# Two-layer transformer with stick-breaking, banded and latent attention and squared-ReLU feed-forward

A Trainium2 kernel in Tile, and a series of changes to it. Each change is traced through the code, then its result is given.

For each of two layers the kernel projects the normalised activations to queries, keys, values and latents, runs three kinds of attention, merges the heads through an output projection and applies a feed-forward block in eight parts. In `mm3` each operand comes as a high and a low F32R part, so one product becomes three accumulating matmuls in PSUM. In `mix`, generator streams of projections advance in proportion to their weights while attention units are pushed between their steps. The output of a unit is traced after the next unit's scores have been traced, or in the closing `drain`. The queries, and the keys and values of the `sb` and `a` units, pass through DRAM tiles in `self.scr`, and recorded dependencies together with the slot counts of each tag order all engines.

## The inputs

The reference program's inputs, by name, type and shape:

~~~text
x_prompt: float32 [1, 1024, 1024]
x_sample: float32 [1, 64, 1024]
cache_a_k: float32 [2, 1, 256, 4, 64]
cache_a_v: float32 [2, 1, 256, 4, 64]
cache_mla_ckv: float32 [2, 1, 256, 256]
cache_mla_krope: float32 [2, 1, 256, 64]
cache_sb_k: float32 [2, 1, 256, 4, 64]
cache_sb_v: float32 [2, 1, 256, 4, 64]
g_mix: float32 [2, 1024]
w_in: float32 [2, 1024, 2112]
g_cq: float32 [2, 256]
g_ckv: float32 [2, 256]
w_uq: float32 [2, 256, 4, 192]
w_ukv: float32 [2, 256, 4, 256]
a_rel_bias: float32 [2, 4, 192]
g_out_a: float32 [2, 256]
g_out_mla: float32 [2, 512]
g_out_sb: float32 [2, 256]
w_out: float32 [2, 1024, 1024]
g_ffn: float32 [2, 1024]
w_up: float32 [2, 1024, 4096]
w_down: float32 [2, 4096, 1024]
g_final: float32 [1024]
~~~

## The kernel

This version passes the check below. Parts that the changes do not touch are left out, as marked.

~~~python
from contextlib import ExitStack
import numpy as np
import concourse.bass as bass
import concourse.tile as tile
from concourse import mybir
F32 = mybir.dt.float32
F32R = mybir.dt.float32r
BF16 = mybir.dt.bfloat16
AF = mybir.ActivationFunctionType
ALU = mybir.AluOpType
AX = mybir.AxisListType
PSUM = bass.MemoryType.PSUM
DRAM = bass.MemoryType.DRAM
DEPTH = 2
TP = 1024
TS = 64
T = TP + TS
PAST = 256
KT = TP + PAST + TS
NT = 9
NKT = 11
CH = [(0, 384), (384, 384), (768, 320)]
KCH = [(0, 448), (448, 448), (896, 448)]
CW = 384
WSLOT = 1024
EPS = 1e-6
N_SB = 17
NEG = -1e30
LN2 = 0.6931471805599453
MLA_SCALE = 192 ** -0.5
G_MIX, G_FFN, G_OUT, G_FIN, G_CQ, G_CKV, G_END = 0, 16, 32, 48, 56, 60, 64
C_ID, C_SBB, C_END = 0, 128, 256
B_U1, B_U2, B_NEG, B_END = 0, 128, 256, 320
def rope_tables():
    inv = (10000.0 ** (-np.arange(32) / 32)).astype(np.float32)
    pos = np.concatenate([np.arange(TP), PAST + np.arange(TS)]).astype(np.float32)
    ang = (pos[:, None] * inv[None]).astype(np.float32).astype(np.float64)
    return np.cos(ang).astype(np.float32), np.sin(ang).astype(np.float32)
def constants():
    c, b = np.zeros((128, C_END), np.float32), np.zeros((128, B_END), np.float32)
# ... lines 41 to 44 left out
    b[0, B_NEG:B_NEG + 64] = NEG
    causal = i[None, :] < i[:, None]
    c[:, C_SBB:C_SBB + 128] = np.where(causal, NEG, 200.0)
    cos, sin = rope_tables()
    cf = np.concatenate([cos.T] * 4, 0)
    sf = np.concatenate([-sin.T, sin.T] * 2, 0)
    kf = np.concatenate([cf[:64], sf[:64]], 0)
    return c, b, np.ascontiguousarray(np.stack([cf, sf], 1)), kf
def at(H, j, k, o, n):
    c = min(o // CW, 2)
    return H[c][:, j, k, o - c * CW:o - c * CW + n]
class Kern:
    def __init__(self, tc, a):
        self.tc, self.nc, self.a = tc, tc.nc, a
    def pool(self, es, name, bufs=1, space=None, side="left"):
        kw = {} if space is None else dict(space=space)
        if space is not DRAM:
            kw["reuse_waits"] = "tile"
        if space is None:
            kw["side"] = side
        return es.enter_context(self.tc.tile_pool(name=name, bufs=bufs, **kw))
    def dma(self, out, in_):
        if in_.dtype == F32R:
            out, in_ = out.bitcast(F32), in_.bitcast(F32)
        return self.nc.sync.dma_start(out=out, in_=in_)
    def tt(self, out, a, b, op, eng=None):
        (eng or self.nc.vector).tensor_tensor(out, a, b, op=op)
    def lo(self, out, x, hi, eng=None):
        self.tt(out, x, hi.bitcast(F32), ALU.subtract, eng)
    def weight(self, src, kt, m, pool=None):
        w = (pool or self.wp).tile([128, 2, WSLOT], F32R, name="w", tag="w")[:, :, :kt * m]
        w = w.rearrange("p j (k m) -> p j k m", k=kt)
        raw = self.wr[0].tile([128, WSLOT], F32, name="wraw", tag=self.wr[1])[:, :kt * m]
        raw = raw.rearrange("p (k m) -> p k m", k=kt)
        self.dma(raw, src)
        self.nc.scalar.copy(w[:, 0], raw)
        self.lo(w[:, 1], raw, w[:, 0], self.weng)
        return w[:, 0], w[:, 1]
    def rstd(self, out, ss, D, p=128):
        nc = self.nc
        m = self.nt.tile([128, CW], F32, name="nm", tag="nsq", bufs=2)[:p, :ss.shape[-1]]
        nc.scalar.activation(out, ss, AF.Ln, scale=2.0 ** -40 / D, bias=self.cb[:p, 0:1])
        nc.scalar.activation(out, out, AF.Exp, scale=-0.5, bias=self.cb[:p, 1:2])
        nc.scalar.activation(m, ss, AF.Identity, scale=-0.5 / D, bias=self.cb[:p, 2:3])
        self.tt(m, m, out, ALU.mult)
        self.tt(m, m, out, ALU.mult)
        nc.vector.scalar_tensor_tensor(out, m, 1.5, out, op0=ALU.add, op1=ALU.mult)
    def squares(self, srcs, n, np=None):
        nc = self.nc
        pool, bufs = (np, 3) if np else (self.nt, 2)
        new = lambda tag, bufs: pool.tile([128, CW], F32, name=tag, tag=tag, bufs=bufs)[:, :n]
        accs, engs = {}, {}
        for k, x in enumerate(srcs):
            e = int(np is not None and k % 3 == 2)
            if e not in accs:
                accs[e] = new(f"nacc{e}", 2 if np else 1)
                nc.scalar.activation(accs[e], x, AF.Square)
            else:
                sq = new("nsq", bufs)
                nc.scalar.activation(sq, x, AF.Square)
                self.tt(accs[e], accs[e], sq, ALU.add, nc.gpsimd if e else None)
        if 1 in accs:
            self.tt(accs[0], accs[0], accs[1], ALU.add)
        sh = pool.tile([128, 2, CW], F32R, name="nsh", tag="nsh", bufs=2 if np else 1)[:, :, :n]
        nc.vector.tensor_copy(sh[:, 0], accs[0])
        self.lo(sh[:, 1], accs[0], sh[:, 0])
        return sh
    def rfeat(self, out, sh, D, mm, ones=None):
        n = sh.shape[-1]
        ps = mm.tile([128, 512], F32, name="mm", tag="mm")[:, :n]
        for j in range(2):
            self.nc.tensor.matmul(ps, self.ones if ones is None else ones, sh[:, j], start=j == 0, stop=j == 1)
        self.rstd(out, ps, D)
    def prep(self, x, gcol, H, mm, np, rT=None):
        nc = self.nc
        rs = []
        for c, (o, n) in enumerate(CH):
            for k in range(8):
# ... lines 123 to 125 left out
                nc.vector.scalar_tensor_tensor(lo, x[:, k, o:o + n], g, hi.bitcast(F32),
                                               op0=ALU.mult, op1=ALU.subtract)
            sh = self.squares([x[:, k, o:o + n] for k in range(8)], n, np)
            r = self.rp.tile([128, CW], F32, name="r", tag="r")
            self.rfeat(r[:, :n], sh, 1024, mm)
            rs.append(r)
            if rT is not None:
                ps = mm.tile([128, 512], F32, name="mm", tag="mm")[:, :6]
                nc.vector.memset(ps, 1.0)
                for i in range(3):
                    w = min(128, n - 128 * i)
                    for j in range(2):
                        nc.tensor.matmul(ps[:w, 2 * i:2 * i + 2], sh[:, j, 128 * i:128 * i + w], self.ones[:, 0:2],
                                         start=j == 0, stop=j == 1)
                self.rstd(rT[:, 6 * c:6 * c + 6], ps, 1024)
        return rs
    def norm_split(self, srcs, n, D, gcol, mm, hi, lo, done=None):
        nc = self.nc
        r = self.nt.tile([128, CW], F32, name="nr", tag="nr")[:, :n]
        self.rfeat(r, self.squares(srcs, n), D, mm)
        for k, x in enumerate(srcs):
            h = self.nt.tile([128, CW], F32, name="nh", tag="nsq", bufs=2)[:, :n]
            nc.vector.scalar_tensor_tensor(h, x, self.gains[:, gcol + k:gcol + k + 1], r, op0=ALU.mult, op1=ALU.mult)
            if hi:
                nc.scalar.copy(hi(k), h)
                self.lo(lo(k), h, hi(k))
            if done:
                done(k, h)
    def mm3(self, ps, whi, wlo, rhs, nk, n, first=True, last=True):
        nc = self.nc
        for k in range(nk):
            nc.tensor.matmul(ps, whi(k), rhs(0, k), start=first and k == 0, stop=False)
            nc.tensor.matmul(ps, whi(k), rhs(1, k), start=False, stop=False)
            nc.tensor.matmul(ps, wlo(k), rhs(0, k), start=False, stop=last and k == nk - 1)
    def phase1(self, l):
        nc, a = self.nc, self.a
        with ExitStack() as e0:
            self.open_attn(e0)
            self.wr = self.pt, "PT"
            self.queue = []
            self.weng = nc.gpsimd
            with ExitStack() as e1:
                self.stg = self.pool(e1, "stg", 2, side="right")
                for g in (self.ft_tile(l, "kc", 0), self.values(l, "sb"), self.ft_tile(l, "qc", 0)):
                    list(g)
                self.cached_values(l)
                ft = lambda name, t: (3, self.ft_tile(l, name, t))
                one = [ft("kc", 1), ft("qc", 1), (3, self.krope(l)), ft("ka", 0), ft("qa", 0), (6, self.values(l, "a")),
                       ft("ka", 1), ft("qa", 1)]
                two = [(6, self.latent(l, "cq")), (6, self.latent(l, "ckv"))]
                two += [(1, self.mla_queries(l, g)) for g in range(5)]
                units = [("sb", h, g) for h in range(4) for g in (4, 0, 1, 2, 3)]
                self.mix(l, units[:N_SB], one, two)
            self.p3 = self.pool(e0, "p3", 1, side="right")
            band = [("a", h, g) for h in range(4) for g in (4, 0, 1, 2, 3)]
            self.mix(l, units[N_SB:] + band[:5], [(1, self.mla_load(l)), (4, self.mla_pair(l, 0))])
            mla = [("mla", h, g) for g in (4, 0, 1, 2, 3) for h in (0, 1)]
            self.mix(l, [u for p in zip(mla, band[5:15]) for u in p])
            self.mix(l, band[15:], [(4, self.mla_pair(l, 1))])
            self.mix(l, [("mla", h, g) for g in (0, 1, 2, 4, 3) for h in (2, 3)])
            self.drain(l)
        self.weng = nc.vector
    def mix(self, l, units, *streams):
        tot = [sum(w for w, _ in st) for st in streams]
        gens = [(c for _, g in st for c in g) for st in streams]
        done = [0.0] * len(streams)
        pushed = 0
        live = set(range(len(streams)))
        while live:
            i = min(live, key=lambda i: done[i] / tot[i])
            c = next(gens[i], None)
            if c is None:
                live.remove(i)
                continue
            done[i] += c
            while pushed < len(units) * min(1, sum(done) / sum(tot)):
                self.push(l, units[pushed])
                pushed += 1
        for u in units[pushed:]:
            self.push(l, u)
    def push(self, l, u):
        st = self.scores(l, *u)
        self.drain(l)
        self.queue.append((u, st))
    def drain(self, l):
        while self.queue:
            u, st = self.queue.pop(0)
            self.output(l, *u, *st)
    def values(self, l, grp):
        ws = [self.weight(self.a["w_v" + grp][l, :, 4 * i:4 * i + 4], 4, 256) for i in range(2)]
        for i in range(NT):
            self.value_tile(l, grp, i, lambda j, k: ws[k // 4][j][:, k % 4])
            yield 0.67
    def cols(self, t):
        return (t * 128, 128) if t < 8 else (TP, TS)
    def value_tile(self, l, grp, i, w):
        nc, a = self.nc, self.a
        o, n = self.cols(i)
        ps = self.mm.tile([128, 512], F32, name="mm", tag="mm")
# ... lines 225 to 239 left out
    def vraw(self):
        return self.stg.tile([128, CW], F32, name="vraw", tag="raw")[:, :256]
    def value_split(self, grp, raw, j, n):
        nc = self.nc
        sp = self.stg.tile([128, 2 * CW], F32R, name="vsp", tag="split")[:, :512]
        sp = sp.rearrange("p (h l d) -> p h l d", h=4, l=2)
        r = raw[:n].rearrange("p (h d) -> p h d", h=4)
        nc.gpsimd.tensor_scalar(sp[:n, :, 0], r, 1.0, 0.0, op0=ALU.mult, op1=ALU.add)
        self.lo(sp[:n, :, 1], r, sp[:n, :, 0])
        self.dma(self.scr["v" + grp][:n, :, j], sp[:n].rearrange("p h l d -> p h (l d)"))
    def cached_values(self, l):
        a = self.a
        for grp in ("sb", "a"):
            for t in range(2):
                raw = self.vraw()
                self.dma(raw, a["c_v" + grp][l, t * 128:t * 128 + 128])
                if grp == "a":
                    lo = 64 if t == 0 else 0
                    self.dma(a["s_av"][l, t * 128 + lo - 64:t * 128 + 64], raw[lo:128])
                self.value_split(grp, raw, 8 + t, 128)
    def krope(self, l):
        nc, a = self.nc, self.a
        hi, lo = self.weight(a["w_kr"][l], 8, 128)
        for (o, n), r in zip(CH, self.rmix):
            ps = self.proj(hi, lo, o, n)
            cs = self.stg.tile([128, CW], F32, name="cs", tag="raw")[:, :n]
            self.dma(cs, a["rope_k"][:, o:o + n])
            y = self.stg.tile([128, CW], F32, name="ky", tag="raw")[:, :n]
# ... lines 268 to 275 left out
            sp = self.stg.tile([128, 2, CW], F32R, name="split", tag="split")[:, 0, :n]
# ... lines 277 to 281 left out
        raw = self.stg.tile([128, CW], F32, name="raw", tag="raw")[:, :PAST]
        sp = self.stg.tile([128, 2, CW], F32R, name="split", tag="split")[:, 0, :PAST]
# ... lines 284 to 286 left out
    def stack(self, sp, y):
        self.nc.scalar.copy(sp[0:64], y[0:64])
        self.lo(sp[64:128], y[0:64], sp[0:64])
    def Hx(self, j, k, o, n):
        return at(self.H, j, k, o, n)
    def proj(self, hi, lo, o, n):
        ps = self.mm.tile([128, 512], F32, name="mm", tag="mm")[:, :n]
        self.mm3(ps, lambda k: hi[:, k], lambda k: lo[:, k], lambda j, k: self.Hx(j, k, o, n), 8, n)
        return ps
    def ft_tile(self, l, name, t):
# ... lines 297 to 300 left out
        for (o, n), r in zip(CH, self.rmix):
            ps = self.proj(hi, lo, o, n)
            raw = self.stg.tile([128, CW], F32, name="raw", tag="raw")[:, :n]
            sp = self.stg.tile([128, 2, CW], F32R, name="split", tag="split")
# ... lines 305 to 331 left out
        if name[0] == "k":
            raw = self.stg.tile([128, CW], F32, name="raw", tag="raw")[:, :PAST]
            sp = self.stg.tile([128, 2, CW], F32R, name="split", tag="split")[:, :, :PAST]
# ... lines 335 to 340 left out
    def latent(self, l, name):
# ... lines 342 to 344 left out
        for (o, n), r in zip(CH, self.rmix):
            x = self.cp.tile([128, 2, CW], F32, name="lat", tag="P")
# ... lines 347 to 349 left out
            sp = [self.stg.tile([128, 2, CW], F32R, name="lsp", tag="split") for _ in range(2)]
            def done(k, h):
                dst = self.scr[name][:, k]
                if name == "cq":
                    self.dma(dst[:, :, o:o + n], sp[k][:, :, :n])
                    return
                self.dma(dst[:, :, o:o + m], sp[k][:, :, :m])
                self.dma(a["p_ckv"][l, k, :, o:o + m], h[:, :m])
                if m < n:
                    self.dma(dst[:, :, TP + PAST:], sp[k][:, :, m:n])
                    self.dma(a["s_ckv"][l, k], h[:, m:n])
# ... lines 361 to 363 left out
            yield 2
    def open_attn(self, es):
        self.kp = self.pool(es, "kp", 2, side="right")
        self.vp = self.pool(es, "vp", 2, side="right")
        self.qp = self.pool(es, "qp", 3, side="right")
        self.sp = self.pool(es, "sp", 2, side="right")
        self.cp = self.pool(es, "cp", 4, side="right")
        self.pt = self.pool(es, "pt", 4, side="right")
        self.sm = self.pool(es, "sm", 4, side="right")
        self.op = self.pool(es, "op", 1, side="right")
        self.ps_s = self.pool(es, "ps_s", 5, PSUM)
        self.mm = self.pool(es, "mm", 3, PSUM)
        self.KV = {}
    def head_kv(self, kind, h):
        if (kind, h) in self.KV:
            return self.KV[kind, h]
        s = {"sb": "c", "a": "a"}[kind]
        K = self.kp.tile([128, KT], F32R, name="K", tag="K")
        V = self.vp.tile([128, NKT, 128], F32R, name="V", tag="V")
        for j in range(2):
            self.dma(K[64 * j:64 * j + 64], self.scr["k" + s][64 * h:64 * h + 64, j])
        self.dma(V[:, 0:10], self.scr["v" + kind][:, h, 0:10])
        self.dma(V[0:64, 10], self.scr["v" + kind][0:64, h, 10])
        self.KV[kind, h] = K, V
        return K, V
    def load_q(self, name, h, t0, n, Q=None):
        if Q is None:
            Q = self.qp.tile([128, 2, 256], F32R, name="Q", tag="Q")
        for j in range(2):
            self.dma(Q[64 * j:64 * j + 64, :, :n], self.scr[name][64 * h:64 * h + 64, :, t0:t0 + n])
        return Q
    def scores(self, l, kind, h, g):
        nc = self.nc
        if g < 4:
            t0, tn = 256 * g, 256
            tiles = []
            for qi in range(2):
                i = 2 * g + qi
                j0 = max(0, i - 4) if kind == "a" else 0
                tiles.append((qi * 128, 128, [(j, j * 128, 128) for j in range(j0, i + 1)], i))
        else:
            t0, tn = TP, TS
            tiles = [(0, 64, [(8, TP, 128), (9, TP + 128, 128), (10, TP + 256, 64)], 8)]
        if kind == "mla":
            K, V = self.mla_kv[h]
            qq = self.sp.tile([128, 2, 2, 256], F32R, name="qq", tag="s")
            Q = self.load_q("qr", h, t0, tn, qq[:, 1])
            qn = qq[:, 0]
            self.dma(qn[:, :, :tn], self.scr["qn"][:, h, :, t0:t0 + tn])
        else:
            K, V = self.head_kv(kind, h)
            Q = self.load_q({"sb": "qc", "a": "qa"}[kind], h, t0, tn)
        P = []
        for qo, m, blocks, i in tiles:
            W = sum(b[2] for b in blocks)
            c0 = blocks[0][1]
            np = 1 if W <= 512 else 2
            pw = W // np
            S = [self.ps_s.tile([128, 512], F32, name="S", tag="S") for _ in range(np)]
            sts = []
            if kind == "mla":
                Kn, Kr = K
                sts += [(qn[:, 0, qo:qo + m], Kn[:, 0]), (qn[:, 0, qo:qo + m], Kn[:, 1]),
                        (qn[:, 1, qo:qo + m], Kn[:, 0])]
                K2 = Kr
            else:
                K2 = K
            sts += [(Q[:, j, qo:qo + m], K2) for j in range(2)]
            masks = []
            if kind != "sb" and i < 8:
                masks.append((B_U1, S[-1][:, pw - 64:pw]))
                if kind == "a" and i >= 4:
                    masks.append((B_U2, S[0][:, 0:64]))
            for si, (st, mv) in enumerate(sts):
                last = si == len(sts) - 1
                if last:
                    for u, mo in masks:
                        nc.tensor.matmul(mo, self.cbf[:, u:u + 128],
                                         self.cbf[:, B_NEG:B_NEG + 64], start=False, stop=False)
                for p in range(np):
                    nc.tensor.matmul(S[p][:m, :pw], st, mv[:, c0 + p * pw:c0 + p * pw + pw], start=si == 0, stop=last)
            S = [s[:m, :pw] for s in S]
            P.append(self.stick(S, m, W, i) if kind == "sb" else self.softmax(S, m, W, i, kind, l, h))
        return tiles, P, V, t0, tn
    def output(self, l, kind, h, g, tiles, P, V, t0, tn):
        nc = self.nc
        items = {}
        for ti, (qo, m, blocks, i) in enumerate(tiles):
            for bi, (j, c, w) in enumerate(blocks):
                items.setdefault((j, w), []).append((ti, bi))
        order = sorted(items, key=lambda jw: (-len(items[jw]), jw[0]))
        packs, cur, cw = [], [], 0
        for jw in order:
            w = sum(tiles[ti][1] for ti, _ in items[jw])
            if cw + w > 512 or (cur and cur[0][0][1] != jw[1]):
                packs.append(cur)
                cur, cw = [], 0
            cur.append((jw, cw, w))
            cw += w
        packs.append(cur)
        O = self.mm.tile([128, 512], F32, name="O", tag="mm")
        total = sum(len(p) for p in packs)
        done = 0
        for pack in packs:
            kw = pack[0][0][1]
            width = sum(x[2] for x in pack)
            tp = self.ps_s.tile([128, 512], F32, name="Tp", tag="S")
            for (j, w), c, n in pack:
                cc = c
                for ti, bi in items[j, w]:
                    m = tiles[ti][1]
                    nc.tensor.transpose(tp[:w, cc:cc + m], P[ti][:, bi * 128:bi * 128 + w],
                                        self.cst[:m, C_ID:C_ID + m])
                    cc += m
            pt = self.pt.tile([128, 2, 512], F32R, name="PT", tag="PT")
            nc.scalar.copy(pt[:kw, 0, :width], tp[:kw, :width])
            nc.vector.scalar_tensor_tensor(pt[:kw, 1, :width], tp[:kw, :width], 1.0, pt[:kw, 0, :width].bitcast(F32),
                                           op0=ALU.min, op1=ALU.subtract)
            for (j, w), c, n in pack:
                qo = tiles[items[j, w][0][0]][0]
                first, last = done == 0, done == total - 1
                out = O[:, qo:qo + n]
                if kind == "mla":
                    seq = [(V(0, j, w), 0), (V(0, j, w), 1), (V(1, j, w), 0)]
                else:
                    seq = [(V[:w, j], 0), (V[:w, j], 1)]
                for x, (st, pj) in enumerate(seq):
                    nc.tensor.matmul(out, st, pt[:w, pj, c:c + n], start=first and x == 0,
                                     stop=last and x == len(seq) - 1)
                done += 1
        ob = self.op.tile([128, 256], F32, name="ob", tag="ob")
        oscr = self.scr["o"]
        if kind == "mla":
            r0, r1, k = 0, 128, 2 + h
            nc.scalar.copy(ob[:, :tn], O[:, :tn])
        else:
            k = h // 2 + (6 if kind == "sb" else 0)
            r0 = 64 * (kind == "a")
            r1 = r0 + 64
            oh = self.op.tile([128, 256], F32, name="oh", tag="oh")
            nc.scalar.copy(oh[r0:r1, :tn], O[64 - r0:128 - r0, :tn])
            self.tt(ob[r0:r1, :tn], O[r0:r1, :tn], oh[r0:r1, :tn], ALU.add)
        w0 = 0 if kind == "mla" else 64 * (h % 2)
        self.dma(oscr[w0:w0 + r1 - r0, k, t0:t0 + tn], ob[r0:r1, :tn])
        acc = self.acc[kind == "mla"][r0:r1, t0:t0 + tn]
        if h == 0:
            nc.scalar.activation(acc, ob[r0:r1, :tn], AF.Square)
        else:
            sq = self.op.tile([128, 256], F32, name="osq", tag="oh")[r0:r1, :tn]
            nc.scalar.activation(sq, ob[r0:r1, :tn], AF.Square)
            self.tt(acc, acc, sq, ALU.add, nc.gpsimd)
    def stick(self, S, m, W, i):
        nc = self.nc
        dw = 128 if i < 8 else 64
        pw = W // len(S)
        Sd = S[-1][:, pw - dw:pw]
        self.tt(Sd, Sd, self.cst[:m, C_SBB:C_SBB + dw], ALU.max)
        e = self.cp.tile([128, 1024], F32, name="e", tag="P")[:m, :W]
        s = self.sp.tile([128, 1024], F32, name="s", tag="s")[:m, :W]
        G = e
        for p, Sp in enumerate(S):
            nc.scalar.activation(e[:, p * pw:p * pw + pw], Sp, AF.Abs)
        nc.scalar.activation(e, e, AF.Exp, scale=-1.0)
        nc.scalar.activation(e, e, AF.Ln, bias=1.0)
        for p, Sp in enumerate(S):
            c = slice(p * pw, p * pw + pw)
            nc.vector.scalar_tensor_tensor(s[:, c], Sp, 0.0, e[:, c], op0=ALU.max, op1=ALU.add)
        nc.vector.tensor_scalar(G[:, W - 1:W], s[:, W - 1:W], -1.0, None, op0=ALU.mult)
        for p in reversed(range(len(S))):
            c0, c1, z = max(p * pw - 1, 0), p * pw + pw - 1, int(p == 0)
            nc.vector.tensor_tensor_scan(G[:, c0:c1][:, ::-1], S[p][:, z:pw][:, ::-1], s[:, c0:c1][:, ::-1],
                                         G[:, c1:c1 + 1], op0=ALU.add, op1=ALU.subtract)
        nc.scalar.activation(G, G, AF.Exp)
        return G
    def band_bias(self, l, h):
        if self.biases.get((l, h)) is None:
            b = self.p3.tile([128, 256], F32, name="bias", tag="bias", bufs=2)
            self.dma(b, self.a["rel"][l, :, h])
            self.nc.vector.tensor_scalar(b, b, self.relc[:, 4 * l + h:4 * l + h + 1], None, op0=ALU.subtract)
            self.biases[l, h] = b
        return self.biases[l, h]
    def softmax(self, S, m, W, i, kind, l, h):
        nc = self.nc
        if kind == "a":
            dw = 128 if i < 8 else 64
            b = min(W, 128 + dw)
            bias = self.band_bias(l, h)
            Sb = S[-1][:, W // len(S) - b:]
            self.tt(Sb, Sb, bias[:m, 128 + dw - b:128 + dw], ALU.add)
        mx = self.sm.tile([128, 6], F32, name="mx", tag="mx")[:m]
        P = self.cp.tile([128, 1024], F32, name="P", tag="P")[:m, :W]
        pw = W // len(S)
        for p, Sp in enumerate(S):
            nc.vector.tensor_reduce(mx[:, p:p + 1], Sp, op=ALU.max, axis=AX.X, negate=True)
        if len(S) == 2:
            self.tt(mx[:, 0:1], mx[:, 0:1], mx[:, 1:2], ALU.min)
        for p, Sp in enumerate(S):
            nc.scalar.activation(P[:, p * pw:p * pw + pw], Sp, AF.Exp, bias=mx[:, 0:1], accum_out=mx[:, 2 + p:3 + p])
        if len(S) == 2:
            self.tt(mx[:, 2:3], mx[:, 2:3], mx[:, 3:4], ALU.add)
        nc.vector.reciprocal(mx[:, 4:5], mx[:, 2:3])
        nc.gpsimd.tensor_scalar(P, P, mx[:, 4:5], 0.0, op0=ALU.mult, op1=ALU.add)
        return P
    def mla_queries(self, l, g):
# ... lines 568 to 571 left out
        cq = self.cp.tile([128, 2, 2, 256], F32R, name="cqc", tag="P")[:, :, :, :n]
        self.dma(cq, self.scr["cq"][:, :, :, o:o + n])
        cy = self.cp.tile([128, 4, 256], F32, name="cy", tag="P")[:, :, :n]
        cs, y = cy[:, 0:2], cy[:, 2:4]
        self.dma(cs, a["rope_q"][:, :, o:o + n])
        def proj(w, i):
            ps = self.mm.tile([128, 512], F32, name="mm", tag="mm")[:, :n]
            self.mm3(ps, lambda k: w[0][:, 2 * i + k], lambda k: w[1][:, 2 * i + k], lambda j, k: cq[:, k, j], 2, n)
            return ps
        sp = self.sp.tile([128, 2, 2, 256], F32R, name="qsp", tag="s")[:, :, :, :n]
# ... lines 582 to 592 left out
        for h2 in range(2):
            sp = self.sp.tile([128, 2, 2, 256], F32R, name="qsp", tag="s")[:, :, :, :n]
# ... lines 595 to 601 left out
    def mla_load(self, l):
        nc, a = self.nc, self.a
        self.ckv = ckv = self.lp.tile([128, 2, 2, KT], F32R, name="ckvn", tag="H")
        self.kr = self.p3.tile([128, KT], F32R, name="krs")
# ... lines 606 to 608 left out
        raw = self.cp.tile([128, 2, 512], F32, name="cckv", tag="P")[:, :, :PAST]
# ... lines 610 to 614 left out
    def mla_pair(self, l, pr):
        nc, ckv = self.nc, self.ckv
        uk, uv = self.weight(self.a["w_uk"][l], 8, 128), self.weight(self.a["w_uv"][l], 4, 256)
        KN = self.lp.tile([128, 2, 2, KT], F32R, name="kn", tag="H")
        V = self.lp.tile([128, 2, NKT, 256], F32R, name="vm", tag="H")
        for hh in range(2):
            h = 2 * pr + hh
            kn = KN[:, hh]
            for o, n in KCH:
                ps = self.mm.tile([128, 512], F32, name="mm", tag="mm")[:, :n]
# ... lines 625 to 631 left out
        for j in range(NKT):
            n = 128 if j < 10 else 64
            o = 128 * j
            ps = self.mm.tile([128, 512], F32, name="mm", tag="mm")[:n, :256]
# ... lines 636 to 643 left out
    def merge(self, l, ex):
        nc, a = self.nc, self.a
        self.x = x = self.pool(ex, "xp", 1).tile([128, 8, T], F32, name="x")
        self.mm = mm = self.pool(ex, "mm3", 8, PSUM)
        with ExitStack() as es:
            OH = self.hpool_tile("oh")
            opl = self.pool(es, "opl", 2, side="right")
            orp = self.pool(es, "orp", 2, side="right")
            for o, n in CH:
                self.dma(x[:, :, o:o + n], (self.scr["x"] if l else a["x"])[:, :, o:o + n])
                for gi, (k0, k1, accs) in enumerate(((6, 8, self.acc[0][0:64]), (0, 2, self.acc[0][64:128]),
                                                     (2, 6, self.acc[1]))):
                    p0, p1 = ((0, 64), (64, 128), (0, 128))[gi]
                    sh = self.nt.tile([128, 2, CW], F32R, name="nsh", tag="nsh")[p0:p1, :, :n]
                    nc.vector.tensor_copy(sh[:, 0], accs[:, o:o + n])
                    self.lo(sh[:, 1], accs[:, o:o + n], sh[:, 0])
                    r = orp.tile([128, CW], F32, name="ro", tag=f"ro{gi}")[:, :n]
                    self.rfeat(r, sh, 128 * (k1 - k0), mm, self.ones[p0:p1])
                    for k in range(k0, k1):
                        ob = opl.tile([128, CW], F32, name="ol", tag="ol", bufs=4)[:, :n]
# ... lines 664 to 666 left out
                        nc.scalar.copy(at(OH, 0, k, o, n), ob)
                        self.lo(at(OH, 1, k, o, n), ob, at(OH, 0, k, o, n), nc.gpsimd)
            self.wx = self.pool(es, "wxo", 1, side="right")
            self.wr = self.pool(es, "wro", 2, side="right"), "wr"
            self.ft_pass(lambda d: a["w_out"][l, d], 8, x, lambda j, k, o, n: at(OH, j, k, o, n), mm)
    def phase3(self, l, last, ex):
        nc, a, x, mm = self.nc, self.a, self.x, self.mm
        with ExitStack() as es:
            H2 = self.hpool_tile("h2")
            with ExitStack() as e2:
                rs = self.prep(x, G_FFN + 8 * l, H2, mm, self.pool(e2, "np", 1, side="right"))
            with ExitStack() as e2:
                up = self.pool(e2, "up", 4, side="right")
                self.wx = self.pool(e2, "wx", 1, side="right")
                self.wr = self.pool(e2, "wr", 2, side="right"), "wr"
                tp = self.pool(e2, "tp", 1, side="right")
                for b in range(8):
                    self.ffn_block(l, b, x, H2, rs, up, tp, mm)
            np = self.pool(es, "np", 1, side="right")
            if last:
                for o, n in CH:
                    self.final(x, o, n, mm, np)
            else:
                for o, n in CH:
                    self.dma(self.scr["x"][:, :, o:o + n], x[:, :, o:o + n])
                self.norm_mix(l + 1, x, mm, np)
    def final(self, x, o, n, mm, np):
        nc = self.nc
        r = self.rp.tile([128, CW], F32, name="r", tag="r")[:, :n]
        self.rfeat(r, self.squares([x[:, k, o:o + n] for k in range(8)], n, np), 1024, mm)
        y = np.tile([128, 8, CW], F32, name="y", tag="y", bufs=2)[:, :, :n]
        for k in range(8):
# ... lines 699 to 706 left out
    def hpool_tile(self, name):
        return [self.lp.tile([128, 2, 8, CW], F32R, name=name, tag="H") for _ in CH]
    def norm_mix(self, l, x, mm, np):
        self.H = self.hpool_tile("h")
        self.rT = self.rp.tile([128, 18], F32, name="rT", tag="rT", bufs=2)
        self.rmix = self.prep(x, G_MIX + 8 * l, self.H, mm, np, self.rT)
    def ft_pass(self, src, nk, x, rhs, mm):
        for ds in ([0, 1, 2], [3], [4], [5, 6, 7]):
            ws = [self.weight(src(d), 8, 128, self.wx if len(ds) > 1 and d == ds[1] else None) for d in ds]
            for o, n in CH:
                for d, (hi, lo) in zip(ds, ws):
                    ps = mm.tile([128, 512], F32, name="mm", tag="mm")[:, :n]
                    self.mm3(ps, lambda k: hi[:, k], lambda k: lo[:, k], lambda j, k: rhs(j, k, o, n), nk, n)
                    self.tt(x[:, d, o:o + n], ps, x[:, d, o:o + n], ALU.add)
    def mm3w(self, pss, whi, wlo, rhs, nk):
        nc = self.nc
        for k in range(nk):
            for ps, (o, n) in zip(pss, CH):
                for j in range(2):
                    nc.tensor.matmul(ps[:, :n], whi(k), rhs(j, k, o, n), start=k == 0 and j == 0, stop=False)
            for ps, (o, n) in zip(pss, CH):
                nc.tensor.matmul(ps[:, :n], wlo(k), rhs(0, k, o, n), start=False, stop=k == nk - 1)
    def ffn_block(self, l, b, x, H, rs, up, tp, mm):
        nc, a = self.nc, self.a
        U = []
        for f in range(4):
            hi, lo = self.weight(a["w_up"][l, 4 * b + f], 8, 128)
            pss = [mm.tile([128, 512], F32, name="mm", tag="mm") for _ in CH]
            if b == 0 and f < 2:
                for ps, (o, n) in zip(pss, CH):
                    self.mm3(ps[:, :n], lambda k: hi[:, k], lambda k: lo[:, k], lambda j, k: at(H, j, k, o, n), 8, n)
            else:
                self.mm3w(pss, lambda k: hi[:, k], lambda k: lo[:, k], lambda j, k, o, n: at(H, j, k, o, n), 8)
            u = up.tile([128, 2, T], F32R, name="u", tag="u")
            for ps, r, (o, n) in zip(pss, rs, CH):
                t = tp.tile([128, CW], F32, name="t", tag="t")[:, :n]
                u2 = tp.tile([128, CW], F32, name="u2", tag="u2")[:, :n]
                nc.vector.scalar_tensor_tensor(t, ps[:, :n], 0.0, r[:, :n], op0=ALU.max, op1=ALU.mult)
                nc.scalar.activation(u[:, 0, o:o + n], t, AF.Square)
                self.tt(u2, t, t, ALU.mult, nc.gpsimd)
                self.lo(u[:, 1, o:o + n], u2, u[:, 0, o:o + n])
            U.append(u)
        rhs = lambda j, k, o, n: U[k][:, j, o:o + n]
        for d2s in ([0], [1], [2], [3]) if b < 7 else ([0], [1, 2, 3]):
            ws = [self.weight(a["w_dn"][l, b, d2], 8, 128, self.wx if b == 7 and d2 == 2 else None)
                  for d2 in d2s]
            tiles = [(2 * d2 + e, w[0][:, 4 * e:4 * e + 4], w[1][:, 4 * e:4 * e + 4])
                     for d2, w in zip(d2s, ws) for e in range(2)]
            if len(d2s) == 1:
                for d, hi, lo in tiles:
                    pss = [mm.tile([128, 512], F32, name="mm", tag="mm") for _ in CH]
                    self.mm3w(pss, lambda k: hi[:, k], lambda k: lo[:, k], rhs, 4)
                    for ps, (o, n) in zip(pss, CH):
                        self.tt(x[:, d, o:o + n], ps[:, :n], x[:, d, o:o + n], ALU.add)
            else:
                for o, n in CH:
                    for d, hi, lo in tiles:
                        ps = mm.tile([128, 512], F32, name="mm", tag="mm")[:, :n]
                        self.mm3(ps, lambda k: hi[:, k], lambda k: lo[:, k], lambda j, k: rhs(j, k, o, n), 4, n)
                        self.tt(x[:, d, o:o + n], ps, x[:, d, o:o + n], ALU.add)
    def build(self):
        nc, a, tc = self.nc, self.a, self.tc
        with ExitStack() as es:
            cp = self.pool(es, "const", 1)
            dp = self.pool(es, "scratch", 1, DRAM)
            self.nt = self.pool(es, "nt", 1)
            self.rp = self.pool(es, "rp", 3)
            self.wp = self.pool(es, "wp", 4)
            self.weng = nc.vector
            self.early, self.biases = {}, {}
            self.lp = self.pool(es, "H", 3)
            nc.scalar.preload_act_table_set("natural_log_exp_and_others")
            self.cst = cp.tile([128, C_END], F32, name="cst")
            self.dma(self.cst, a["consts"])
            self.gains = cp.tile([128, G_END], F32, name="gains")
            self.dma(self.gains, a["gains"])
            self.relc = cp.tile([128, 8], F32, name="relc")
            self.dma(self.relc, a["relc"])
            self.cbf = cp.tile([128, B_END], BF16, name="cbf")
            units = self.nt.tile([128, CW], F32, name="units", tag="nsq", bufs=2)[:, :B_END]
            self.dma(units, a["units"])
            nc.vector.tensor_copy(self.cbf, units)
            self.cb = cp.tile([128, 4], F32, name="cb")
            nc.vector.memset(self.cb[:, 0:1], EPS * 2.0 ** -40)
            nc.vector.memset(self.cb[:, 1:2], -20.0 * LN2)
            nc.vector.memset(self.cb[:, 2:3], -0.5 * EPS)
            one = self.nt.tile([128, CW], F32, name="one", tag="nsq", bufs=2)[:, :128]
            nc.vector.memset(one, 1.0)
            self.ones = cp.tile([128, 128], F32R, name="ones")
            nc.vector.tensor_copy(self.ones, one)
            self.scr = {}
            for n, s, d in (("x", [128, 8, T], F32), ("o", [128, 8, T], F32),
                            ("qc", [256, 2, T], F32R), ("qa", [256, 2, T], F32R), ("qr", [256, 2, T], F32R),
                            ("kc", [256, 2, KT], F32R), ("ka", [256, 2, KT], F32R), ("kr", [128, KT], F32R),
                            ("qn", [128, 4, 2, T], F32R),
                            ("vsb", [128, 4, NKT, 128], F32R), ("va", [128, 4, NKT, 128], F32R),
                            ("cq", [128, 2, 2, T], F32R), ("ckv", [128, 2, 2, KT], F32R)):
                self.scr[n] = dp.tile(s, d, name="scr_" + n)
            with ExitStack() as e0:
                self.wr = self.pool(e0, "wr0", 2, side="right"), "wr"
                self.early[0, "kc", 0] = self.weight(a["w_ft"][0, 2], 8, 128)
                x = self.pool(e0, "x0", 1, side="right").tile([128, 8, T], F32, name="x")
                np = self.pool(e0, "np", 1, side="right")
                mm = self.pool(e0, "mm0", 4, PSUM)
                for o, n in CH:
                    self.dma(x[:, :, o:o + n], a["x"][:, :, o:o + n])
                self.norm_mix(0, x, mm, np)
            for l in range(DEPTH):
                with ExitStack() as ea:
                    accp = self.pool(ea, "accp", 1, side="right")
                    self.acc = [accp.tile([128, T], F32, name=f"acc{i}") for i in range(2)]
                    self.phase1(l)
# ... lines 819 to 822 left out
def _tiles(w, k, m):
    K, M = w.shape
    return np.ascontiguousarray(w.reshape(K // 128, 128, M // m, m).transpose(2, 1, 0, 3))
def _ft(x):
    s = x.shape
    return np.ascontiguousarray(np.swapaxes(x, -1, -2).reshape(s[:-2] + (s[-1] // 128, 128, s[-2])))
def layout(inp):
    f = {k: np.asarray(v) for k, v in inp.items()}
    d = {}
    x = np.concatenate([f["x_prompt"][0], f["x_sample"][0]], 0)
# ... lines 833 to 871 left out
OUTS = {
# ... lines 873 to 877 left out
def unlayout(r):
    y = r["y"].transpose(1, 0, 2).reshape(1024, T).T
    ft = lambda z: np.swapaxes(z.reshape(DEPTH, 256, -1), 1, 2)
    heads = lambda z: np.ascontiguousarray(z.reshape(DEPTH, 1, -1, 4, 64))
    seq = lambda z: np.ascontiguousarray(z[:, None])
    return (np.ascontiguousarray(y[None, :TP]), np.ascontiguousarray(y[None, TP:]),
            heads(ft(r["p_ak"])), heads(r["p_av"]), seq(ft(r["p_ckv"])), seq(np.swapaxes(r["p_kr"], 1, 2)),
            heads(ft(r["p_sbk"])), heads(r["p_sbv"]),
            heads(ft(r["s_ak"])), heads(r["s_av"]), seq(ft(r["s_ckv"])), seq(np.swapaxes(r["s_kr"], 1, 2)),
            heads(ft(r["s_sbk"])), heads(r["s_sbv"]))
def kernel(**inputs):
    import concourse.bacc as _bacc
    from concourse.bass_utils import run_bass_kernel_spmd as _run
    nc = _bacc.Bacc("TRN2", target_bir_lowering=False, num_devices=1)
    arrays = layout(inputs)
    aps = {n: nc.dram_tensor("in_" + n, v.shape, mybir.dt.from_np(v.dtype), kind="ExternalInput").ap()
           for n, v in arrays.items()}
    aps.update({n: nc.dram_tensor("out_" + n, s, F32, kind="ExternalOutput").ap() for n, s in OUTS.items()})
    with tile.TileContext(nc, schedule_with_timeline_sim=True) as tc:
        Kern(tc, aps).build()
    r = _run(nc, [{"in_" + n: v for n, v in arrays.items()}], core_ids=[0])
    return unlayout({n: r.results[0]["out_" + n] for n in OUTS})
~~~

## The check

Each version is built for the chip and then run in the instruction-level simulator with its race detector on. The run must end, and the outputs must be finite and agree with the reference within bounds. A version can fail by a data race (a PSUM bank conflict among them), a semaphore race, a deadlock, NaN or inf, wrong values, a read of memory that it has not written, or a refusal by the build. The simulator fills memory that was never written with NaN and refuses most reads of bytes that still belong to an earlier tile. Tile gives a tile its slot at its first write; tiles of one tag take their slots in the order in which the code first writes them, while other ready work may be reordered; a deadlock over slots is found when the kernel is built.

## Change 1, to the kernel above

~~~diff
--- before.py
+++ after.py
@@ -24,7 +24,7 @@
 CW = 384
 WSLOT = 1024
 EPS = 1e-6
-N_SB = 17
+N_SB = 16
 NEG = -1e30
 LN2 = 0.6931471805599453
 MLA_SCALE = 192 ** -0.5
@@ -74,7 +74,7 @@
     def weight(self, src, kt, m, pool=None):
         w = (pool or self.wp).tile([128, 2, WSLOT], F32R, name="w", tag="w")[:, :, :kt * m]
         w = w.rearrange("p j (k m) -> p j k m", k=kt)
-        raw = self.wr[0].tile([128, WSLOT], F32, name="wraw", tag=self.wr[1])[:, :kt * m]
+        raw = self.wr.tile([128, WSLOT], F32, name="wraw", tag="wraw")[:, :kt * m]
         raw = raw.rearrange("p (k m) -> p k m", k=kt)
         self.dma(raw, src)
         self.nc.scalar.copy(w[:, 0], raw)
@@ -161,7 +161,6 @@
         nc, a = self.nc, self.a
         with ExitStack() as e0:
             self.open_attn(e0)
-            self.wr = self.pt, "PT"
             self.queue = []
             self.weng = nc.gpsimd
             with ExitStack() as e1:
@@ -667,7 +666,6 @@
                         nc.scalar.copy(at(OH, 0, k, o, n), ob)
                         self.lo(at(OH, 1, k, o, n), ob, at(OH, 0, k, o, n), nc.gpsimd)
             self.wx = self.pool(es, "wxo", 1, side="right")
-            self.wr = self.pool(es, "wro", 2, side="right"), "wr"
             self.ft_pass(lambda d: a["w_out"][l, d], 8, x, lambda j, k, o, n: at(OH, j, k, o, n), mm)
     def phase3(self, l, last, ex):
         nc, a, x, mm = self.nc, self.a, self.x, self.mm
@@ -678,7 +676,6 @@
             with ExitStack() as e2:
                 up = self.pool(e2, "up", 4, side="right")
                 self.wx = self.pool(e2, "wx", 1, side="right")
-                self.wr = self.pool(e2, "wr", 2, side="right"), "wr"
                 tp = self.pool(e2, "tp", 1, side="right")
                 for b in range(8):
                     self.ffn_block(l, b, x, H2, rs, up, tp, mm)
@@ -771,7 +768,8 @@
             dp = self.pool(es, "scratch", 1, DRAM)
             self.nt = self.pool(es, "nt", 1)
             self.rp = self.pool(es, "rp", 3)
-            self.wp = self.pool(es, "wp", 4)
+            self.wp = self.pool(es, "wp", 3)
+            self.wr = self.pool(es, "wr", 2)
             self.weng = nc.vector
             self.early, self.biases = {}, {}
             self.lp = self.pool(es, "H", 3)
@@ -802,9 +800,8 @@
                             ("vsb", [128, 4, NKT, 128], F32R), ("va", [128, 4, NKT, 128], F32R),
                             ("cq", [128, 2, 2, T], F32R), ("ckv", [128, 2, 2, KT], F32R)):
                 self.scr[n] = dp.tile(s, d, name="scr_" + n)
+            self.early[0, "kc", 0] = self.weight(a["w_ft"][0, 2], 8, 128)
             with ExitStack() as e0:
-                self.wr = self.pool(e0, "wr0", 2, side="right"), "wr"
-                self.early[0, "kc", 0] = self.weight(a["w_ft"][0, 2], 8, 128)
                 x = self.pool(e0, "x0", 1, side="right").tile([128, 8, T], F32, name="x")
                 np = self.pool(e0, "np", 1, side="right")
                 mm = self.pool(e0, "mm0", 4, PSUM)
~~~

The change stages raw weights in a permanent two-buffer `wr` pool instead of `PT` and local pools, cuts `wp` to three buffers, moves the early weight load ahead of the `with` block that opens `x0`, and sets `N_SB` to 16. Two things are to be checked: whether the left-side pools fit beside every right-side pool, and whether three `w` slots cover the weights that interleaved `mix` streams hold at once.

A `w` tile is `[128, 2, WSLOT]` in F32R, 8 KiB per partition, and a raw tile is 4 KiB. Four `w` slots took 32 KiB on the left; three `w` and two `wraw` slots take 24 + 8 = 32 KiB. The right side only loses `wr0`, `wro` and a local `wr`, so the pools fit.

By the weights in `one`, `values(l, "a")` starts at 15 of 27 and steps by 0.67. `two` ends its latents at 12/17 = 0.706. Value tile 5 ends at 19.02/27 = 0.704 and tile 6 at 0.729, so group 0 of `mla_queries` is traced before value tiles 7 and 8. `ws` holds two slots. The queries need two weights for their five groups: the four heads of `qn` by two blocks of 128 fill one slot's 1024 columns, and `qr` needs another.

The fourth weight waits for `ws`. `ws` waits for tiles 7 and 8, whose `mm` tiles are first written after group 0's. Group 0's `mm` tile for that weight waits for the weight, which closes the circle.

Verdict: it deadlocks.

Result: the version deadlocked.

~~~text
DeadlockException: Deadlock detected!
Tile K_4234 (needed by I-4236, InstDMACopy from kernel.py::69) is waiting for a slot of tag 'K' (without tag= or offset=, a tile's tag is its name) of pool 'kp' (bufs=2); all of that tag's slots are held by K_2658, K_3722.
Tile ckvn_3914 (needed by I-3917, InstDMACopy from kernel.py::69) is waiting for a slot of tag 'H' of pool 'H' (bufs=3); all of that tag's slots are held by h_125, h_126, h_127.
Tile wraw_3656 (needed by I-3657, InstDMACopy from kernel.py::69) is waiting for a slot of tag 'wraw' (without tag= or offset=, a tile's tag is its name) of pool 'wr' (bufs=2); all of that tag's slots are held by wraw_2955, wraw_3231.
[cut]
~~~

## Change 2, to the kernel above

~~~diff
--- before.py
+++ after.py
@@ -771,7 +771,8 @@
             dp = self.pool(es, "scratch", 1, DRAM)
             self.nt = self.pool(es, "nt", 1)
             self.rp = self.pool(es, "rp", 3)
-            self.wp = self.pool(es, "wp", 4)
+            self.wp = self.pool(es, "wp", 3)
+            self.wr = self.pool(es, "wr", 2)
             self.weng = nc.vector
             self.early, self.biases = {}, {}
             self.lp = self.pool(es, "H", 3)
~~~

The change cuts the `wp` pool from four buffers to three and opens a two-buffer pool `wr`, assigned to `self.wr` at the start of `build`. Two things are to be checked: whether three `w` slots suffice for all weights live together across the streams of `mix`, and whether `self.wr` is a pool-and-tag pair at every call of `weight`.

`values` makes two `weight` calls for `ws`, and its nine value tiles read `ws[k // 4]`, so both slots stay taken until tile 8. By the weights, `one` reaches these tiles at 15/27, and `two` reaches `mla_queries` at 12/17 = 0.706. After six tiles `one` stands at 19.02/27 = 0.704 and traces a seventh; at 0.729 it yields to group 0. The queries' five groups need two weights: in `proj`, `2 * i + k` over four `qn` heads fills 8 × 128 = 1024 columns, and `qr` has its own. That is 2 + 2 against 3 slots.

The last of the four cannot be written until `ws` is released. That needs value tiles 7 and 8. Their `ps` tiles share tag `mm` and are first written behind group 0's `ps` for the missing weight, which cannot start. Each waits on the other.

The bare pool in `self.wr` is replaced by a pair before the early `weight` call; `phase1`, `merge` and `phase3` each bind their own pair. Only the `w` circle stops the build.

Verdict: it deadlocks.

Result: the version deadlocked.

~~~text
DeadlockException: Deadlock detected!
Tile K_4229 (needed by I-4231, InstDMACopy from kernel.py::69) is waiting for a slot of tag 'K' (without tag= or offset=, a tile's tag is its name) of pool 'kp' (bufs=2); all of that tag's slots are held by K_2572, K_3573.
Tile ckvn_3973 (needed by I-3976, InstDMACopy from kernel.py::69) is waiting for a slot of tag 'H' of pool 'H' (bufs=3); all of that tag's slots are held by h_128, h_129, h_130.
Tile w_3007 (needed by I-3010, InstTensorCopy from kernel.py::80) is waiting for a slot of tag 'w' (without tag= or offset=, a tile's tag is its name) of pool 'wp' (bufs=3); all of that tag's slots are held by w_2500, w_2505, w_3002.
[cut]
~~~

## Change 3, to the kernel above

~~~diff
--- before.py
+++ after.py
@@ -25,6 +25,7 @@
 WSLOT = 1024
 EPS = 1e-6
 N_SB = 17
+OFF = 1600
 NEG = -1e30
 LN2 = 0.6931471805599453
 MLA_SCALE = 192 ** -0.5
@@ -204,13 +205,29 @@
         for u in units[pushed:]:
             self.push(l, u)
     def push(self, l, u):
-        st = self.scores(l, *u)
-        self.drain(l)
+        st = []
+        new = self.scores(l, *u, st)
+        if not self.queue:
+            list(new)
+        else:
+            u0, s0 = self.queue.pop(0)
+            old = list(self.packs(s0[0]))
+            n = len(old)
+            gen = self.output(l, *u0, *s0, old)
+            k = 1 if u[2] == 4 else 2
+            done = 0
+            for i in range(k):
+                next(new, None)
+                while done < n * (i + 1) // k:
+                    next(gen, None)
+                    done += 1
+            list(new)
+            list(gen)
         self.queue.append((u, st))
     def drain(self, l):
         while self.queue:
             u, st = self.queue.pop(0)
-            self.output(l, *u, *st)
+            list(self.output(l, *u, *st, self.packs(st[0])))
     def values(self, l, grp):
         ws = [self.weight(self.a["w_v" + grp][l, :, 4 * i:4 * i + 4], 4, 256) for i in range(2)]
         for i in range(NT):
@@ -392,7 +409,7 @@
         for j in range(2):
             self.dma(Q[64 * j:64 * j + 64, :, :n], self.scr[name][64 * h:64 * h + 64, :, t0:t0 + n])
         return Q
-    def scores(self, l, kind, h, g):
+    def scores(self, l, kind, h, g, res):
         nc = self.nc
         if g < 4:
             t0, tn = 256 * g, 256
@@ -414,6 +431,7 @@
             K, V = self.head_kv(kind, h)
             Q = self.load_q({"sb": "qc", "a": "qa"}[kind], h, t0, tn)
         P = []
+        res += [tiles, P, V, t0, tn]
         for qo, m, blocks, i in tiles:
             W = sum(b[2] for b in blocks)
             c0 = blocks[0][1]
@@ -444,9 +462,8 @@
                     nc.tensor.matmul(S[p][:m, :pw], st, mv[:, c0 + p * pw:c0 + p * pw + pw], start=si == 0, stop=last)
             S = [s[:m, :pw] for s in S]
             P.append(self.stick(S, m, W, i) if kind == "sb" else self.softmax(S, m, W, i, kind, l, h))
-        return tiles, P, V, t0, tn
-    def output(self, l, kind, h, g, tiles, P, V, t0, tn):
-        nc = self.nc
+            yield
+    def packs(self, tiles):
         items = {}
         for ti, (qo, m, blocks, i) in enumerate(tiles):
             for bi, (j, c, w) in enumerate(blocks):
@@ -458,9 +475,12 @@
             if cw + w > 512 or (cur and cur[0][0][1] != jw[1]):
                 packs.append(cur)
                 cur, cw = [], 0
-            cur.append((jw, cw, w))
+            cur.append((jw, cw, w, items[jw]))
             cw += w
         packs.append(cur)
+        return packs
+    def output(self, l, kind, h, g, tiles, P, V, t0, tn, packs):
+        nc = self.nc
         O = self.mm.tile([128, 512], F32, name="O", tag="mm")
         total = sum(len(p) for p in packs)
         done = 0
@@ -468,9 +488,9 @@
             kw = pack[0][0][1]
             width = sum(x[2] for x in pack)
             tp = self.ps_s.tile([128, 512], F32, name="Tp", tag="S")
-            for (j, w), c, n in pack:
+            for (j, w), c, n, it in pack:
                 cc = c
-                for ti, bi in items[j, w]:
+                for ti, bi in it:
                     m = tiles[ti][1]
                     nc.tensor.transpose(tp[:w, cc:cc + m], P[ti][:, bi * 128:bi * 128 + w],
                                         self.cst[:m, C_ID:C_ID + m])
@@ -479,8 +499,8 @@
             nc.scalar.copy(pt[:kw, 0, :width], tp[:kw, :width])
             nc.vector.scalar_tensor_tensor(pt[:kw, 1, :width], tp[:kw, :width], 1.0, pt[:kw, 0, :width].bitcast(F32),
                                            op0=ALU.min, op1=ALU.subtract)
-            for (j, w), c, n in pack:
-                qo = tiles[items[j, w][0][0]][0]
+            for (j, w), c, n, it in pack:
+                qo = tiles[it[0][0]][0]
                 first, last = done == 0, done == total - 1
                 out = O[:, qo:qo + n]
                 if kind == "mla":
@@ -491,6 +511,7 @@
                     nc.tensor.matmul(out, st, pt[:w, pj, c:c + n], start=first and x == 0,
                                      stop=last and x == len(seq) - 1)
                 done += 1
+            yield
         ob = self.op.tile([128, 256], F32, name="ob", tag="ob")
         oscr = self.scr["o"]
         if kind == "mla":
~~~

The change turns `scores` and `output` into generators, moves pack construction into `packs`, and makes `push` interleave a new unit's scores with the previous unit's output. Two things are to be checked: whether `push` runs every pack and the tail of `output` exactly once with a filled `st`, and whether the interleaved first writes of `S`, `P`, `PT` and `mm` tiles leave no circular slot wait.

`k` is 1 for `g == 4` and 2 otherwise, the length of `tiles`, so each `next(new, None)` traces one tile. The first also runs `res += [tiles, P, V, t0, tn]`, and `P` is appended to in place. `n * (i + 1) // k` equals `n` on the last pass, so each pack is yielded once and `list(gen)` runs the tail. `drain` exhausts the last unit.

In code order the `P` tag reaches two old plus two new tiles, 4 of 4. Each tile's `S`, at most 2 of 5, is consumed before its `yield`. A pack holds one `Tp` and one `PT`. `O` keeps 1 of 3 `mm` slots across the second tile's scores, which write no `mm` tile. The earliest unfinished instruction therefore finds its slot, because later tiles of its tag cannot overtake it.

`S` and `O` are `[128, 512]` F32, one 2 KiB bank each. The Trainium skill's PSUM page confines what a starting matmul clears to its own bank, so the open sum in `O` survives.

Verdict: it passes the check.

Result: the version passed the check.

## Change 4, on top of change 3

~~~diff
--- before.py
+++ after.py
@@ -200,7 +200,8 @@
                 continue
             done[i] += c
             while pushed < len(units) * min(1, sum(done) / sum(tot)):
-                self.push(l, units[pushed])
+                with self.tc.high_priority(offset=OFF):
+                    self.push(l, units[pushed])
                 pushed += 1
         for u in units[pushed:]:
             self.push(l, u)
~~~

The change wraps the `push` call inside the main loop of `mix` in `high_priority(offset=OFF)`, leaving the trailing pushes and `drain` at normal priority. Two things are to be checked: whether attention units and projection streams can still obtain the slots they share under `P`, `s`, `PT` and `mm` without a cycle, and whether raised loads from `self.scr` stay behind the writes they depend on.

The `with` block changes priority but not code order, and tiles of one tag are first written in code order. Between pushes the queued unit keeps at most two `P` tiles; `mla_queries` adds `cqc` and `cy`, making 4 of 4, and inside a push two old and two new tiles again make 4. A stick's `s` tile is last read inside `stick`. A pack holds one of four `PT` slots and `O` one of three `mm` slots. A raised unit cannot overtake a stream's tile of the same tag, so the earliest unfinished instruction in code order still finds a slot.

`self.scr` is built by `dp.tile`, so its writes and reads are recorded dependencies. Head 2 starts at unit 10, pushed when 17 × `sum(done)` / 44 exceeds 10, so the sum is above 25.8. `two` gives at most 17, hence `one` is past 6, where `kc` 1 and `qc` 1 end. The Trainium skill's DMA page names the completion semaphore as what orders two transfers; a load still waiting on it is not ready, whatever its priority.

Verdict: it passes the check.

Result: the version passed the check.
